# A change to a kernel

A Trainium2 kernel in Tile for eight cores. Each change is traced through the code before it is run; then its result is given, and at the end why.

## The inputs

From the reference program:

~~~python
D_MODEL = 2048
BATCH = 1
SEQ = 512
DEPTH = 1
CONV_WIDTH = D_MODEL // 2
ATTN_WIDTH = D_MODEL - CONV_WIDTH
DIFF_HEAD_DIM = 64
V_HEAD_DIM = 2 * DIFF_HEAD_DIM
N_DIFF_HEADS = ATTN_WIDTH // V_HEAD_DIM
CONV_KERNEL = 31
D_FF = -(-8 * D_MODEL // (3 * 256)) * 256
IN_WIDTH = 2 * CONV_WIDTH + 3 * ATTN_WIDTH
Q_BLOCK = 128
EPS = 1e-6
LN_EPS = 1e-5
kernel_name = "hymba_conformer_conv_diff_attn_swiglu"
_first_inputs = setup_float32
_narrow_inputs = setup_float32
~~~

The reference program's inputs, by name, type and shape, before any split over the cores:

~~~text
x: bfloat16 [1, 512, 2048]
norm1_g: bfloat16 [1, 2048]
w_in: bfloat16 [1, 2048, 5120]
conv_w: bfloat16 [1, 31, 1024]
conv_b: bfloat16 [1, 1024]
conv_ln_g: bfloat16 [1, 1024]
conv_ln_b: bfloat16 [1, 1024]
lam_q1: bfloat16 [1, 64]
lam_k1: bfloat16 [1, 64]
lam_q2: bfloat16 [1, 64]
lam_k2: bfloat16 [1, 64]
subln_g: bfloat16 [1, 128]
w_out: bfloat16 [1, 2048, 2048]
norm2_g: bfloat16 [1, 2048]
w_gate: bfloat16 [1, 2048, 5632]
w_up: bfloat16 [1, 2048, 5632]
w_down: bfloat16 [1, 5632, 2048]
final_g: bfloat16 [2048]
~~~

## The kernel

This version passes the check below. Parts that the changes do not touch are left out, as marked.

~~~python
import numpy as np
import ml_dtypes
import concourse.bass as bass
import concourse.tile as tile
from concourse import mybir
BF = mybir.dt.bfloat16
F32 = mybir.dt.float32
AF = mybir.ActivationFunctionType
OP = mybir.AluOpType
AX = mybir.AxisListType
MESH = ("core_a", "core_b", "hbm")
GROUPS = [list(range(8))]
EPS = 1e-6
LN_EPS = 1e-5
def input_shard_spec():
    return {
        "conv_w": (None, None, MESH),
        "conv_b": (None, MESH),
        "conv_ln_g": (None, MESH),
        "conv_ln_b": (None, MESH),
        "norm2_g": (None, MESH),
        "w_out": (None, None, MESH),
        "w_gate": (None, None, MESH),
        "w_up": (None, None, MESH),
        "w_down": (None, MESH, None),
    }
def _constants():
    p = np.arange(128)
    ident = np.eye(128, dtype=np.float32)
    mask = np.where(p[None, :] <= p[:, None], 0.0, -1e30).astype(np.float32)
    sel = np.zeros((128, 8, 128), np.float32)
    for r in range(8):
# ... lines 33 to 36 left out
    for g in range(8):
        rep[g, g::8] = 1.0
    grp = (p[:, None] // 8 == p[None, :] // 8).astype(np.float32) / 2048
    selb = np.zeros((128, 4, 128), np.float32)
    for i in range(4):
        selb[i, i] = 1.0
        selb[4 + i, i] = 1.0
    small = np.concatenate([ident, mask, rep, selb.reshape(128, 512)], 1).astype(ml_dtypes.bfloat16)
    return small, sel.reshape(128, 1024).astype(ml_dtypes.bfloat16), grp
def kernel(tc, ins, outs):
    nc = tc.nc
    V, A, PE, PO, SP = nc.vector, nc.scalar, nc.tensor, nc.gpsimd, nc.sync
# ... lines 49 to 65 left out
    ):
        pid = SP.partition_id()
        pidv = V.partition_id()
        w_in = o2.tile([128, 16, 5, 128], BF, name="w_in", offset=0)
        w_out = wp.tile([128, 16, 256], BF, name="w_out")
        w_g = wp.tile([128, 16, 2, 704], BF, name="w_g")
        w_m = wp.tile([128, 16, 2, 64], BF, name="w_m")
        xt = o1.tile([128, 2, 2048], BF, name="xt", offset=0)
        xown = wp.tile([128, 4, 256], BF, name="xown")
        small = wp.tile([128, 3, 128], BF, name="small")
        selb = wp.tile([8, 4, 128], BF, name="selb")
        sel = wp.tile([128, 8, 128], BF, name="sel")
        grp = wp.tile([128, 128], F32, name="grp")
        vecs = wp.tile([6, 128], BF, name="vecs")
        vecw = wp.tile([31, 128], BF, name="vecw")
        vec1 = wp.tile([16, 128], BF, name="vec1")
        lamv = wp.tile([1, 4, 64], BF, name="lamv")
        fg8 = wp.tile([8, 256], BF, name="fg8")
# ... lines 84 to 86 left out
        A.dma_start(out=small[:, 0, :], in_=d_small[:, 0:128])
        A.dma_start(out=vec1[:], in_=ins["norm1_g"][:, :].flatten().rearrange("(a b) -> a b", b=128))
        A.dma_start(out=xt[:, 1, :], in_=x[0, 128:256, :])
        A.dma_start(out=vecw[:], in_=ins["conv_w"][0, :, :])
# ... lines 91 to 101 left out
        def load_in(js, n):
            for k in range(0, 16, n):
                for j in range(js.start, js.stop):
                    SP.dma_start(out=w_in[:, k:k + n, j, :], in_=win_v[:, k:k + n, j, bass.ds(pid * 128, 128)])
        xown_v = x[0, :, :].rearrange("(t p) c -> p t c", p=128)
        SP.dma_start(out=xown[:, 2:4, :], in_=xown_v[:, 2:4, bass.ds(pid * 256, 256)])
        load_in(slice(0, 2), 4)
        load_in(slice(2, 4), 4)
        load_in(slice(4, 5), 4)
        def load_late():
            PO.memset(w_out[0:1, 0, 0:2], 0.0)
            SP.dma_start(out=w_out[:], in_=ins["w_out"][0, :, :].rearrange("(t p) c -> p t c", p=128))
            SP.dma_start(out=xown[:, 0:2, :], in_=xown_v[:, 0:2, bass.ds(pid * 256, 256)])
            load_gu(0, [0])
            load_gu(1, [0], 0, 2)
        def load_misc():
            PO.memset(sel[0:1, 0, 0:2], 0.0)
            PO.memset(grp[0:1, 0:2], 0.0)
            SP.dma_start(out=fg8[:], in_=ins["final_g"][:].rearrange("(a b) -> a b", b=256))
            SP.dma_start(out=sel[:].rearrange("p a b -> p (a b)"), in_=d_sel[:, :])
            SP.dma_start(out=grp[:], in_=d_grp[:, :])
        def load_wd(a):
            if a == 0:
                PO.memset(w_d[0:1, 0:3, 0:2], 0.0)
                SP.dma_start(out=w_d[:, 0:3, :], in_=ins["w_down"][0, 0:384, :].rearrange("(t p) c -> p t c", p=128))
                return
            PO.memset(w_d[0:1, 3:5, 0:2], 0.0)
            PO.memset(w_d5[0:1, 0, 0:2], 0.0)
            PO.memset(w_d5[64:65, 0, 0:2], 0.0)
            SP.dma_start(out=w_d[:, 3:5, :], in_=ins["w_down"][0, 384:640, :].rearrange("(t p) c -> p t c", p=128))
            wd5 = ins["w_down"][0, 640:704, :].rearrange("p (a b c) -> b p a c", a=2, b=2)
            for b in range(2):
                SP.dma_start(out=w_d5[64 * b:64 * b + 64, :, :], in_=wd5[b])
        def load_wdp():
            PO.memset(w_d5p[0:1, 0:2, 0:2], 0.0)
            PO.memset(w_d5p[64:65, 0:2, 0:2], 0.0)
            wd5 = ins["w_down"][0, 640:704, :].rearrange("p (g a b c) -> a b p g c", g=8, a=2, b=2)
            for a in range(2):
                for b in range(2):
                    SP.dma_start(out=w_d5p[64 * b:64 * b + 64, a, :].rearrange("p (g c) -> p g c", g=8), in_=wd5[a, b])
        def load_gu(q, js, lo=0, hi=4):
            for j in js:
                k0, k1 = 4 * q + lo, 4 * q + hi
                PO.memset(w_g[0:1, k0, j, 0:2], 0.0)
                SP.dma_start(out=w_g[:, k0:k1, j, :],
                             in_=ins[("w_gate", "w_up")[j]][0, 128 * k0:128 * k1, :].rearrange("(t p) c -> p t c", p=128))
        xT = o1.tile([128, 16, 256], BF, name="xT", offset=16384)
        xTb = o1.tile([128, 8, 2, 256], BF, name="xTb", offset=24576)
        xTv = [xT[:], xTb[:].rearrange("p a b c -> p (a b) c")]
        xTo = sp.tile([128, 2, 256], BF, name="xTo")
        ss_src = sp.tile([128, 2], F32, name="ss_src")
        ss_dst = sp.tile([128, 8, 2], F32, name="ss_dst")
        g1o = sp.tile([128, 2], F32, name="g1o")
        junko = sp.tile([128, 256], BF, name="junko")
        junk = o3.tile([128, 2048], BF, name="junk", offset=0)
        ssx = sp.tile([128, 4], F32, name="ssx")
        rsx = sp.tile([128, 4], F32, name="rsx")
        sv = sp.tile([128, 53], F32, name="sv")
        g1, g2, conv_b, ln_g, ln_b, subg, cw = (sv[:, 0:16], sv[:, 16:18], sv[:, 18:19], sv[:, 19:20],
                                                sv[:, 20:21], sv[:, 21:22], sv[:, 22:53])
        cwh = sp.tile([128, 31], F32, name="cwh")
        lnh = sp.tile([128, 2], F32, name="lnh")
        sub8 = sp.tile([128, 1], F32, name="sub8")
        diag = sp.tile([128, 31, 128], BF, name="diag")
        ones = sp.tile([128, 128], BF, name="ones")
        lams = sp.tile([128, 2], F32, name="lams")
        nlam = sp.tile([128, 1], F32, name="nlam")
        fg = sp.tile([128, 256], F32, name="fg")
        hpad = sp.tile([128, 542], BF, name="hpad")
        qT = sp.tile([128, 512], BF, name="qT")
        kT = sp.tile([128, 512], BF, name="kT")
        vt = sp.tile([128, 4, 128], BF, name="vt")
        H = range(2)
        mixT = [[o4.tile([128, 8, 256], BF, name=f"mixT{h}{i}", offset=8192 * h + 4096 * i) for i in range(2)] for h in H]
        hT = [o5.tile([128, 8, 2, 256], BF, name=f"hT{h}", offset=8192 * h) for h in H]
        st_src = [sp.tile([128, 4], F32, name=f"st_src{h}") for h in H]
        st_dst = [sp.tile([128, 8, 4], F32, name=f"st_dst{h}") for h in H]
        xs_src = [sp.tile([128, 2], F32, name=f"xs_src{h}") for h in H]
        xs_dst = [sp.tile([128, 8, 2], F32, name=f"xs_dst{h}") for h in H]
        avg = sp.tile([128, 2], BF, name="avg")
        mconv = [sp.tile([128, 256], BF, name=f"mconv{h}") for h in H]
        mattn = [sp.tile([128, 256], BF, name="mattn")] * 2
        hown = [sp.tile([128, 2, 256], BF, name=f"hown{h}") for h in H]
        fin_src = {}
        V.memset(ones[:], 1.0)
        V.memset(avg[:, 0:1], 1.0 / 1024)
        V.memset(avg[:, 1:2], 1.0 / 2048)
        V.memset(hpad[:, 0:30], 0.0)
        epst = sp.tile([128, 2], F32, name="epst")
        nhalf = sp.tile([128, 4], F32, name="nhalf")
        V.memset(nhalf[:], -0.5)
        def pw(o, i):
            PO.tensor_tensor(out=o, in0=i, in1=nhalf[:, 0:i.shape[1]], op=OP.pow)
        hl = sp.tile([128, 8], BF, name="hl")
        hlx = sp.tile([128, 8], BF, name="hlx")
        V.memset(hlx[:], 0.0)
        def tpf(name):
            return ptp.tile([128, 512], F32, name=name, tag="tp")
        def acc(name):
            return pacc.tile([128, 512], F32, name=name, tag="acc")
        def tps():
            return ptp.tile([128, 1024], BF, name="tpb", tag="tp")
        def scb(name):
            return psc.tile([128, 512], F32, name=name, tag="sc")
        def prep_g1():
            p = tps()
            PE.transpose(p[:, 0:16], vec1[:], ident[0:16, 0:16])
            V.tensor_copy(out=sv[:, 0:16], in_=p[:, 0:16])
        def prep_cw():
            p = tps()
            PE.transpose(p[:, 0:31], vecw[:], ident[0:31, 0:31])
            V.tensor_copy(out=sv[:, 22:53], in_=p[:, 0:31])
            V.tensor_scalar(out=cwh[:], in0=cw, scalar1=0.5, scalar2=None, op0=OP.mult)
        def prep_vec():
            p = tps()
            PE.transpose(p[:, 0:6], vecs[:], ident[0:6, 0:6])
            V.tensor_copy(out=sv[:, 16:22], in_=p[:, 0:6])
            V.tensor_scalar(out=lnh[:], in0=sv[:, 19:21], scalar1=0.5, scalar2=None, op0=OP.mult)
            V.tensor_scalar(out=sub8[:], in0=subg, scalar1=0.8, scalar2=None, op0=OP.mult)
        def prep_lam():
            pl = tpf("pl")
            PE.matmul(pl[:, 0:256], lhsT=ones[0:1, :], rhs=lamv[:].rearrange("p a b -> p (a b)"), start=True, stop=True)
            lsb = rp.tile([128, 4, 64], F32, name="lsb", tag="f32", bufs=6)
            V.tensor_copy(out=lsb[:].rearrange("p a b -> p (a b)"), in_=pl[:, 0:256])
            lamt = rp.tile([128, 4, 64], F32, name="lamt", tag="f32", bufs=6)[:, 0:2, :]
            for i in range(2):
                V.tensor_tensor(out=lamt[:, i, :], in0=lsb[:, 2 * i, :], in1=lsb[:, 2 * i + 1, :], op=OP.mult)
            V.reduce_sum(out=lams[:], in_=lamt, axis=AX.X)
            le = rp.tile([128, 2], F32, name="le")
            A.activation(out=le[:], in_=lams[:], func=AF.Exp)
            lst["le"] = le
        def prep_nlam():
            le = lst["le"]
            V.tensor_tensor(out=nlam[:], in0=le[:, 1:2], in1=le[:, 0:1], op=OP.subtract)
            V.tensor_scalar(out=nlam[:], in0=nlam[:], scalar1=-0.2, scalar2=None, op0=OP.add)
        def prep_fg():
            pf = tpf("pf")
            PE.matmul(pf[:, 0:256], lhsT=rep[0:8, :], rhs=fg8[:], start=True, stop=True)
            A.copy(out=fg[:], in_=pf[:, 0:256])
        def prep_diag(js, eng):
            for j in js:
                eng.tensor_scalar(out=diag[:, j, :], in0=ident, scalar1=cw[:, j:j + 1], scalar2=0.5, op0=OP.mult, op1=OP.mult)
        def hilo(v, n, hl):
            V.tensor_copy(out=hl[:, 0:n], in_=v)
            V.tensor_tensor(out=hl[:, 4:4 + n], in0=v, in1=hl[:, 0:n], op=OP.subtract)
        def hl_row(hl):
            p = tps()
            PE.transpose(p[0:8, 0:128], hl[:], ident)
            row = rp.tile([8, 128], BF, name="row")
            A.copy(out=row[:], in_=p[0:8, 0:128])
            return row
        def bcast(ps, row, n):
            for i in range(n):
                PE.matmul(ps[:, 128 * i:128 * i + 128], lhsT=selb[:, i, :], rhs=row[:], start=True, stop=True)
        def norm_x(t):
            A.activation(out=junk[:], in_=xt[:, t, :], func=AF.Square, accum_out=ssx[:, t:t + 1])
        def rs_x(h):
            v = rsx[:, 2 * h:2 * h + 2]
            if h == 1:
                V.reduce_sum(out=ssx[:, 2:4], in_=ss_dst[:].rearrange("p r f -> p f r"), axis=AX.X)
            V.tensor_scalar(out=v, in0=ssx[:, 2 * h:2 * h + 2], scalar1=1.0 / 2048, scalar2=EPS, op0=OP.mult, op1=OP.add)
            pw(v, v)
        def rs_xb(h):
            rs_xhl(h)
            rs_xrow()
        def rs_xhl(h):
            hilo(rsx[:, 2 * h:2 * h + 2], 2, hlx)
        def rs_xrow():
            lst["x"] = hl_row(hlx)
        def rs_x2(h):
            ps = tpf("prx")
            bcast(ps, lst["x"], 2)
            A.copy(out=rsb[:, 256 * h:256 * h + 256], in_=ps[:, 0:256])
        def xpose(t, hf):
            xpose_cp(t, hf, xpose_pe(t, hf))
        def xpose_pe(t, hf):
            p = pacc.tile([128, 1024], BF, name="xp", tag="acc")
            pv = p[:].rearrange("p (k t) -> p k t", k=8)
            for i in range(8):
                kt = 8 * hf + i
                PE.transpose(pv[:, i, :], xt[:, t, 128 * kt:128 * kt + 128], ident)
            return pv
        def xpose_cp(t, hf, pv):
            ks = slice(8 * hf, 8 * hf + 8)
            V.tensor_tensor(out=xT[:, ks, 128 * t:128 * t + 128], in0=pv,
                            in1=g1[:, ks].unsqueeze(2).to_broadcast([128, 8, 128]), op=OP.mult)
        def own_x():
            p = tps()
            for t in range(2):
                for ct in range(2):
                    PE.transpose(p[:, 256 * ct + 128 * t:256 * ct + 128 * t + 128], xown[:, 2 + t, 128 * ct:128 * ct + 128], ident)
            V.tensor_copy(out=g1o[:], in_=sv[:, bass.ds(pidv * 2, 2)])
            for ct in range(2):
                V.tensor_scalar(out=xTo[:, ct, :], in0=p[:, 256 * ct:256 * ct + 256], scalar1=g1o[:, ct:ct + 1], scalar2=None, op0=OP.mult)
            for t in range(2):
                A.activation(out=junko[:], in_=xown[:, 2 + t, :], func=AF.Square, accum_out=ss_src[:, t:t + 1])
        def own_send(cc, sem):
            inc = cc.remote_dma_broadcast_einops(xTb[:].rearrange("p a b c -> p a (b c)"), xTo[:].rearrange("p b c -> p (b c)"),
                                                 remote_sem=sem, repeat="R p f -> S p R f")
            inc += cc.remote_dma_broadcast_einops(ss_dst[:], ss_src[:], remote_sem=sem, repeat="R p f -> S p R f")
            cc.wait_inc(sem, inc, acquire=[xTb[:], ss_dst[:]])
        def in_mm(h, kt, js):
            for j in js:
                if j < 4:
                    bank, o = inp[h][j // 2], 256 * (j % 2)
                    PE.matmul(bank[:, o:o + 256], lhsT=w_in[:, kt, j, :], rhs=xTv[h][:, kt, :],
                              start=kt == 0 and j % 2 == 0, stop=kt == 15, skip_group_check=True)
                else:
                    for t in range(2):
                        ts = slice(128 * t, 128 * t + 128)
                        PE.matmul(inp[h][2][:, 128 * t:128 * t + 128], lhsT=xTv[h][:, kt, ts], rhs=w_in[:, kt, 4, :],
                                  start=kt == 0 and t == 0, stop=kt == 15, skip_group_check=True)
        def fin_ag(h):
            p = inp[h][0]
            hs = slice(256 * h, 256 * h + 256)
            gs = rp.tile([128, 256], F32, name="gs", tag="f32", bufs=6)
            V.tensor_tensor(out=gs[:], in0=p[:, 256:512], in1=rsb[:, hs], op=OP.mult)
            th = rp.tile([128, 256], F32, name="th", tag="f32", bufs=6)
            A.activation(out=th[:], in_=gs[:], func=AF.Tanh, scale=0.5)
            ar = rp.tile([128, 256], F32, name="ar", tag="f32", bufs=6)
            V.tensor_tensor(out=ar[:], in0=p[:, 0:256], in1=rsb[:, hs], op=OP.mult)
            lst["ag"] = (th, ar)
        def fin_ag_b(h):
            th, ar = lst["ag"]
            V.scalar_tensor_tensor(out=hpad[:, 30 + 256 * h:286 + 256 * h], in0=th[:], scalar=1.0, in1=ar[:],
                                   op0=OP.add, op1=OP.mult)
        def fin_qk(h):
            hs = slice(256 * h, 256 * h + 256)
            for j, dst in enumerate((qT, kT)):
                V.tensor_tensor(out=dst[:, hs], in0=inp[h][1][:, 256 * j:256 * j + 256], in1=rsb[:, hs], op=OP.mult)
        def fin_v(h):
            for t in range(2):
                g = 2 * h + t
                A.activation(out=vt[:, g, :], in_=inp[h][2][:, 128 * t:128 * t + 128], func=AF.Copy, scale=rsx[:, g:g + 1])
        inp = {}
        cst = {}
        lst = {}
        NPE = (17, 0)
        NDV = (26, 20)
        side = {}
        def conv_dve(h, lo, hi):
            if lo == NPE[h]:
                side[h] = [rp.tile([128, 256], F32, name=f"cd{i}", bufs=1) for i in range(2)]
            for j in range(lo, hi):
                cd = side[h][(j - NPE[h]) % 2]
                src = hpad[:, j + 256 * h:j + 256 * h + 256]
                if j == NPE[h]:
                    V.tensor_scalar(out=cd[:], in0=src, scalar1=cwh[:, j:j + 1], scalar2=conv_b, op0=OP.mult, op1=OP.add)
                elif j == NPE[h] + 1:
                    V.tensor_scalar(out=cd[:], in0=src, scalar1=cwh[:, j:j + 1], scalar2=None, op0=OP.mult)
                else:
                    V.scalar_tensor_tensor(out=cd[:], in0=src, scalar=cwh[:, j:j + 1], in1=cd[:], op0=OP.mult, op1=OP.add)
            if hi == NDV[h]:
                a, b = side[h]
                V.tensor_tensor(out=a[:], in0=a[:], in1=b[:], op=OP.add)
        def conv_pool(h, lo, hi):
            if lo == NDV[h]:
                side[h, 1] = rp.tile([128, 256], F32, name="cp", bufs=1)
            cp = side[h, 1]
            for j in range(lo, hi):
                src = hpad[:, j + 256 * h:j + 256 * h + 256]
                m = cp if j == NDV[h] else rp.tile([128, 256], F32, name="cm", bufs=4)
                A.activation(out=m[:], in_=src, func=AF.Copy, scale=cwh[:, j:j + 1])
                if j > NDV[h]:
                    PO.tensor_tensor(out=cp[:], in0=cp[:], in1=m[:], op=OP.add)
        def conv(h, lo, hi):
            if lo == 0:
                cst[h] = acc("pc")
            pc = cst[h]
            for j in range(lo, hi):
                PE.matmul(pc[:, 0:256], lhsT=diag[:, j, :], rhs=hpad[:, j + 256 * h:j + 256 * h + 256],
                          start=j == 0, stop=j == NPE[h] - 1)
        def conv_evac(h):
            pc = cst.get(h)
            c32 = rp.tile([128, 256], F32, name="c32", tag="f32", bufs=6)
            c16 = [rp.tile([128, 256], BF, name=f"c16{i}", bufs=1) for i in range(2)]
            if h in side:
                V.tensor_tensor(out=c32[:], in0=side[h][0][:], in1=side[h, 1][:], op=OP.add)
                if NPE[h]:
                    V.tensor_tensor(out=c32[:], in0=c32[:], in1=pc[:, 0:256], op=OP.add)
                A.activation(out=c16[1][:], in_=c32[:], func=AF.Square)
                A.copy(out=c16[0][:], in_=c32[:])
            else:
                A.activation(out=c16[1][:], in_=pc[:, 0:256], func=AF.Square, bias=conv_b)
                A.activation(out=c16[0][:], in_=pc[:, 0:256], func=AF.Identity, bias=conv_b)
                A.activation(out=c32[:], in_=pc[:, 0:256], func=AF.Identity, bias=conv_b)
            cst[h] = (c32, c16, pc)
        def conv_stats(h, cc, sem):
            c32, c16, pc = cst[h]
            ps = tpf("pst")
            for i in range(2):
                for t in range(2):
                    PE.matmul(ps[:, 2 * i + t:2 * i + t + 1], lhsT=c16[i][:, 128 * t:128 * t + 128], rhs=avg[:, 0:1], start=True, stop=True)
            V.tensor_copy(out=st_src[h][:], in_=ps[:, 0:4])
            inc = cc.remote_dma_broadcast_einops(st_dst[h][:], st_src[h][:], remote_sem=sem, repeat="R p f -> S p R f")
            cc.wait_inc(sem, inc, acquire=[st_dst[h][:]])
        def conv_ln_a(h):
            tk = rp.tile([128, 4], F32, name="tk")
            m2 = rp.tile([128, 2], F32, name="m2")
            V.reduce_sum(out=tk[:], in_=st_dst[h][:].rearrange("p r f -> p f r"), axis=AX.X)
            V.tensor_tensor(out=m2[:], in0=tk[:, 0:2], in1=tk[:, 0:2], op=OP.mult)
            V.tensor_tensor(out=m2[:], in0=tk[:, 2:4], in1=m2[:], op=OP.subtract)
            V.tensor_scalar(out=m2[:], in0=m2[:], scalar1=0.0, scalar2=LN_EPS, op0=OP.max, op1=OP.add)
            pw(tk[:, 2:4], m2[:])
            lst[h] = tk
        def conv_ln_b(h):
            tk = lst[h]
            V.scalar_tensor_tensor(out=tk[:, 0:2], in0=tk[:, 0:2], scalar=-1.0, in1=tk[:, 2:4], op0=OP.mult, op1=OP.mult)
            hilo(tk[:], 4, hl)
        def conv_ln_t(h):
            lst["row"] = hl_row(hl)
        def conv_ln_c(h):
            c32, c16, pc = cst[h]
            ps = tpf("pst3")
            bcast(ps, lst["row"], 4)
            d = rp.tile([128, 256], F32, name="d", tag="f32", bufs=6)
            V.tensor_tensor(out=d[:], in0=ps[:, 256:512], in1=c32[:], op=OP.mult)
            V.tensor_tensor(out=d[:], in0=ps[:, 0:256], in1=d[:], op=OP.add)
            lst[h] = d
        def conv_ln_d(h, cc, sem):
            d = lst[h]
            t2 = rp.tile([128, 256], F32, name="t2", tag="f32", bufs=6)
            A.activation(out=t2[:], in_=d[:], func=AF.Tanh, bias=lnh[:, 1:2], scale=lnh[:, 0:1])
            dz = rp.tile([128, 256], F32, name="dz", tag="f32", bufs=6)
            V.tensor_scalar(out=dz[:], in0=d[:], scalar1=lnh[:, 0:1], scalar2=lnh[:, 1:2], op0=OP.mult, op1=OP.add)
            d = dz
            V.scalar_tensor_tensor(out=mconv[h][:], in0=t2[:], scalar=1.0, in1=d[:], op0=OP.add, op1=OP.mult)
            inc = cc.remote_dma_broadcast_einops(mixT[h][0][:], mconv[h][:], remote_sem=sem, repeat="R p f -> S p R f")
            cc.wait_inc(sem, inc, acquire=[mixT[h][0][:]])
        ast = {}
        def scores(qt):
            scores_mm(qt)
            scores_sm(qt)
        def scores_mm(qt):
            n = 128 * (qt + 1)
            ps = [acc("s0"), acc("s1")] if qt != 2 else [scb("s0"), scb("s1")]
            for c in range(2):
                r = slice(64 * c, 64 * c + 64)
                PE.matmul(ps[c][:, 0:n], lhsT=qT[r, 128 * qt:128 * qt + 128], rhs=kT[r, 0:n], start=True, stop=False)
            for c in range(2):
                PE.matmul(ps[c][:, n - 128:n], lhsT=ident, rhs=maskt, start=False, stop=True)
            ast[qt] = ps
        def scores_sm(qt):
            ps = ast[qt]
            n = 128 * (qt + 1)
            mx = rp.tile([128, 2], F32, name="mx")
            pr = rp.tile([128, 2, 512], BF, name="pr")
            ssum = rp.tile([128, 2], F32, name="ssum")
            rc = rp.tile([128, 2], F32, name="rc")
            for c in range(2):
                V.reduce_max(out=mx[:, c:c + 1], in_=ps[c][:, 0:n], axis=AX.X)
            V.tensor_scalar(out=mx[:], in0=mx[:], scalar1=-0.125, scalar2=None, op0=OP.mult)
            for c in range(2):
                A.activation(out=pr[:, c, 0:n], in_=ps[c][:, 0:n], func=AF.Exp, bias=mx[:, c:c + 1], scale=0.125,
                             accum_out=ssum[:, c:c + 1])
            ast[qt] = (pr, rc, ssum)
        def probs(qt):
            n = 128 * (qt + 1)
            pr, rc, ssum = ast[qt]
            dgp = rp.tile([128, 128], BF, name="dgp")
            V.reciprocal(out=rc[:], in_=ssum[:])
            V.scalar_tensor_tensor(out=rc[:, 1:2], in0=rc[:, 1:2], scalar=ssum[:, 0:1], in1=nlam[:], op0=OP.mult, op1=OP.mult)
            V.tensor_scalar(out=dgp[:], in0=ident, scalar1=rc[:, 1:2], scalar2=None, op0=OP.mult)
            ast[qt] = (pr, rc, dgp)
        def pT(qt):
            pr, rc, dgp = ast[qt]
            n = qt + 1
            p = tpf("paT")
            for b in range(n):
                bs = slice(128 * b, 128 * b + 128)
                PE.matmul(p[:, bs], lhsT=pr[:, 0, bs], rhs=ident, start=True, stop=False)
                PE.matmul(p[:, bs], lhsT=pr[:, 1, bs], rhs=dgp[:], start=False, stop=True)
            aT = rp.tile([128, 4, 128], BF, name="aT")
            A.copy(out=aT[:, 0:n, :].rearrange("p a b -> p (a b)"), in_=p[:, 0:128 * n])
            ast[qt] = (aT, rc)
        def pv(qt):
# ... lines 478 to 484 left out
            if qt % 2 == 0:
                ast["so"] = rp.tile([128, 2], F32, name="so")
            so = ast["so"][:, qt % 2:qt % 2 + 1]
            jo = rp.tile([128, 128], BF, name="jo")
            on = rp.tile([128, 128], BF, name="on")
            A.activation(out=jo[:], in_=po, func=AF.Square, scale=rc[:, 0:1], accum_out=so)
            ast[qt] = (po, so, on, rc)
        def pv_rs(h):
            so = ast["so"]
            V.tensor_scalar(out=so[:], in0=so[:], scalar1=1.0 / 128, scalar2=EPS, op0=OP.mult, op1=OP.add)
            pw(so[:], so[:])
        def pvn(qt):
            po, so, on, rc = ast[qt]
            V.tensor_scalar(out=on[:], in0=po, scalar1=so, scalar2=rc[:, 0:1], op0=OP.mult, op1=OP.mult)
            ast[qt] = on
        def oT(qt):
            p = tps()
            PE.transpose(p[:, 0:128], ast[qt][:], ident)
            h, q = qt // 2, qt % 2
            V.tensor_scalar(out=mattn[h][:, 128 * q:128 * q + 128], in0=p[:, 0:128], scalar1=sub8[:], scalar2=None, op0=OP.mult)
        def attn_send(h, cc, sem):
            inc = cc.remote_dma_broadcast_einops(mixT[h][1][:], mattn[h][:], remote_sem=sem, repeat="R p f -> S p R f")
            cc.wait_inc(sem, inc, acquire=[mixT[h][1][:]])
        rst = {}
        xst = {}
        def out_proj(h, part, first):
            if first:
                rst[h] = [acc("pout"), acc("pout")]
            for ct in range(2):
                ps = rst[h][ct]
                if first:
                    for t in range(2):
                        PE.matmul(ps[:, 128 * t:128 * t + 128], lhsT=xown[:, 2 * h + t, 128 * ct:128 * ct + 128], rhs=ident,
                                  start=t == 0, stop=False, skip_group_check=True)
                for kt in range(8 * part, 8 * part + 8):
                    PE.matmul(ps[:, 0:256], lhsT=w_out[:, kt, 128 * ct:128 * ct + 128], rhs=mixT[h][part][:, kt - 8 * part, :],
                              start=False, stop=not first and kt % 8 == 7, skip_group_check=True)
        def x2_evac(h):
            pss = rst[h]
            x2 = rp.tile([128, 2, 256], BF, name="x2", bufs=1)
            sq = rp.tile([128, 2, 256], BF, name="sq", bufs=1)
            V.tensor_scalar(out=hown[h][:, 0, :], in0=pss[0][:, 0:256], scalar1=g2[:, 0:1], scalar2=None, op0=OP.mult)
            A.activation(out=hown[h][:, 1, :], in_=pss[1][:, 0:256], func=AF.Copy, scale=g2[:, 1:2])
            for ct in range(2):
                A.activation(out=sq[:, ct, :], in_=pss[ct][:, 0:256], func=AF.Square)
            for ct in range(2):
                V.tensor_copy(out=x2[:, ct, :], in_=pss[ct][:, 0:256])
            xst[h] = (x2, sq)
        def x2_send(h, cc, sem):
            xst["inc"] = cc.remote_dma_broadcast_einops(hT[h][:].rearrange("p a b c -> p a (b c)"),
                                                 hown[h][:].rearrange("p b c -> p (b c)"),
                                                 remote_sem=sem, repeat="R p f -> S p R f")
        def x2_stats(h, cc, sem):
            x2, sq = xst[h]
            inc = xst["inc"]
            ps = tpf("pxs")
            for t in range(2):
                for ct in range(2):
                    PE.matmul(ps[:, t:t + 1], lhsT=sq[:, ct, 128 * t:128 * t + 128], rhs=avg[:, 1:2], start=ct == 0, stop=ct == 1)
            A.copy(out=xs_src[h][:], in_=ps[:, 0:2])
            inc += cc.remote_dma_broadcast_einops(xs_dst[h][:], xs_src[h][:], remote_sem=sem, repeat="R p f -> S p R f")
            cc.wait_inc(sem, inc, acquire=[hT[h][:], xs_dst[h][:]])
        def x2_tok(h):
            x2, sq = xst[h]
            p = tps()
            for t in range(2):
                for ct in range(2):
                    PE.transpose(p[:, 256 * t + 128 * ct:256 * t + 128 * ct + 128], x2[:, ct, 128 * t:128 * t + 128], ident)
            V.tensor_copy(out=x2tok[:, 2 * h:2 * h + 2, :].rearrange("p a b -> p (a b)"), in_=p[:, 0:512])
        def x2_rs(h):
            tk = rp.tile([128, 2], F32, name="tkx")
            V.reduce_sum(out=tk[:], in_=xs_dst[h][:].rearrange("p r f -> p f r"), axis=AX.X)
            V.tensor_scalar(out=tk[:], in0=tk[:], scalar1=EPS, scalar2=None, op0=OP.add)
            pw(tk[:], tk[:])
            rst[h] = tk
        def x2_rs_b(h):
            x2_rs_hl(h)
            x2_rs_row()
        def x2_rs_hl(h):
            hilo(rst[h][:], 2, hlx)
        def x2_rs_row():
            xst["row"] = hl_row(hlx)
        def x2_rs_c(h):
            row = xst["row"]
            ps = tpf("pxr2")
            bcast(ps, row, 2)
            rs = rp.tile([128, 256], F32, name="rs")
            A.copy(out=rs[:], in_=ps[:, 0:256])
            rst[h] = rs
        gst = {}
        def gu(h, c):
            gu_mm(h, c)
            gu_ev(h, c)
# ... lines 578 to 590 left out
        def gu_t(t, c):
            h, o = t // 2, 128 * (t % 2)
            hv = hT[h][:].rearrange("p a b c -> p (a b) c")
            ps = acc("pgt")
            for j in range(2):
                for kt in range(16):
                    PE.matmul(ps[:, 128 * j:128 * j + 128], lhsT=w_g[:, kt, j, 128 * c:128 * c + 128], rhs=hv[:, kt, o:o + 128],
                              start=kt == 0, stop=kt == 15)
            rsl = rst[h][:, o:o + 128]
            gp, tg, up = (rp.tile([128, 256], F32, name=nm, tag="f32", bufs=6)[:, 0:128] for nm in ("gp", "tg", "up"))
            V.tensor_tensor(out=gp, in0=ps[:, 0:128], in1=rsl, op=OP.mult)
            A.activation(out=tg, in_=gp, func=AF.Tanh, scale=0.5)
            V.scalar_tensor_tensor(out=up, in0=ps[:, 128:256], scalar=0.5, in1=rsl, op0=OP.mult, op1=OP.mult)
            V.scalar_tensor_tensor(out=gp, in0=tg, scalar=1.0, in1=gp, op0=OP.add, op1=OP.mult)
            V.tensor_tensor(out=act[:, c, 128 * t:128 * t + 128], in0=gp, in1=up, op=OP.mult)
        def gu_ev(h, c):
            rs = rst[h]
            hs = slice(256 * h, 256 * h + 256)
            ps = gst[h, c]
            if c < 5:
                n, gsl, usl = 128, ps[:, 0:256], ps[:, 256:512]
                rsl = rs[:]
            else:
                n, gsl, usl = 64, ps[0:64, 0:256], ps[64:128, 0:256]
                rsl = rs[64:128, :]
            gp = rp.tile([128, 256], F32, name="gp", tag="f32", bufs=6)
            tg = rp.tile([128, 256], F32, name="tg", tag="f32", bufs=6)
            up = rp.tile([128, 256], F32, name="up", tag="f32", bufs=6)
            V.tensor_tensor(out=gp[0:n, :], in0=gsl, in1=rs[0:n, :], op=OP.mult)
            A.activation(out=tg[0:n, :], in_=gp[0:n, :], func=AF.Tanh, scale=0.5)
            if c < 5:
                V.scalar_tensor_tensor(out=up[:], in0=usl, scalar=0.5, in1=rsl, op0=OP.mult, op1=OP.mult)
            else:
                up2 = rp.tile([128, 256], F32, name="up2", bufs=1)
                V.scalar_tensor_tensor(out=up2[64:128, :], in0=usl, scalar=0.5, in1=rsl, op0=OP.mult, op1=OP.mult)
                A.copy(out=up[0:64, :], in_=up2[64:128, :])
            V.scalar_tensor_tensor(out=gp[0:n, :], in0=tg[0:n, :], scalar=1.0, in1=gp[0:n, :], op0=OP.add, op1=OP.mult)
            PO.tensor_tensor(out=act[0:n, c, hs], in0=gp[0:n, :], in1=up[0:n, :], op=OP.mult)
            if c == 5:
                A.copy(out=act[64:128, c, hs], in_=act[0:64, c, hs])
        def down(t, a, mid=None):
            ts = slice(128 * t, 128 * t + 128)
            pss = [acc("pd"), acc("pd")]
            last5 = a == 0
            split = t == 3 and a == 1
            if split:
                ph = [pss[1][:, 0:256], scb("pdh")[:, 0:256]]
            w_dp = w_d[:].rearrange("p k (g c) -> p k g c", g=8)
            def five():
                for b in range(2):
                    if split and b == 1:
                        for hc in H:
                            PE.matmul(ph[hc], lhsT=act[64:128, 5, ts], rhs=w_d5p[64:128, a, 256 * hc:256 * hc + 256],
                                      start=True, stop=False)
                        continue
                    PE.matmul(pss[b][:], lhsT=act[64 * b:64 * b + 64, 5, ts], rhs=(w_d5 if t < 3 else w_d5p)[64 * b:64 * b + 64, a, :],
                              start=not last5, stop=last5)
            if not last5:
                five()
            order = [(b, kt) for b in range(2) for kt in range(5)]
            if a == 0:
                order = [(b, kt) for b in range(2) for kt in range(4)] + [(0, 4), (1, 4)]
            for b, kt in order:
                q = 2 * a + b
                if split and b == 1:
                    continue
                w = w_d[:, kt, 512 * q:512 * q + 512] if t < 3 else w_dp[:, kt, :, 64 * q:64 * q + 64]
                PE.matmul(pss[b][:], lhsT=act[:, kt, ts], rhs=w,
                          start=last5 and kt == 0, stop=not last5 and kt == 4)
            if split:
                for hc in H:
                    for kt in range(5):
                        PE.matmul(ph[hc], lhsT=act[:, kt, ts],
                                  rhs=w_dp[:, kt, 4 * hc:4 * hc + 4, 192:256], start=False, stop=kt == 4)
            if last5:
                five()
            for b in range(2):
                q = 2 * a + b
                if split and b == 1:
                    for hc in H:
                        cs = slice(512 * q + 256 * hc, 512 * q + 256 * hc + 256)
                        V.tensor_tensor(out=part[t][:, cs], in0=ph[hc], in1=zpad[:, cs], op=OP.add)
                    continue
                o = part[t][:, 512 * q:512 * q + 512]
                if t == 3:
                    V.tensor_tensor(out=o, in0=pss[b][:], in1=zpad[:, 512 * q:512 * q + 512], op=OP.add)
                elif b == 0:
                    A.copy(out=o, in_=pss[b][:])
                else:
                    V.tensor_copy(out=o, in_=pss[b][:])
                if mid is not None and b == 0:
                    mid()
            if t < 3 and a == 1:
                dst = part[t][:, bass.ds(pidv * 256, 256)]
                V.tensor_tensor(out=dst, in0=dst, in1=x2tok[:, t, :], op=OP.add)
        def rs_send(t, cc, sem):
            inc = cc.remote_dma_broadcast_einops(rec[t][:], part[t][:], remote_sem=sem, rearrange="R (S t) (g c) -> S (t g) R c",
                                                 sizes=dict(g=8))
            cc.wait_inc(sem, inc, acquire=[rec[t][:]])
        NG = (4, 2, 2)
        NO = (0, 4, 6)
        def rs_part(a, cc, sem):
            inc = cc.remote_dma_broadcast_einops(rech[a][:], part[3][:, 256 * NO[a]:256 * (NO[a] + NG[a])], remote_sem=sem,
                                                 rearrange="R (S t) c -> S (R t) c")
            cc.wait_inc(sem, inc, acquire=[rech[a][:]])
        fst = {}
        def fin_tot(t):
            tot = rp.tile([128, 256], F32, name="tot")
            fst[t] = tot
            return tot
        def fin_sum(t, hs=H):
            tot = fst[t] if t in fst else fin_tot(t)
            for h in hs:
                cs = slice(128 * h, 128 * h + 128)
                V.reduce_sum(out=tot[:, cs], in_=rec[t][:, :, cs].rearrange("p r c -> p c r"), axis=AX.X)
        def fin_part(a):
            if a == 0:
                fst[3] = scb("pfin")
                fst[4] = acc("pfin2")
            for q in range(NG[a] // 2):
                o = fst[3][:, 64 * q + 32 * NO[a]:64 * q + 32 * NO[a] + 64] if a < 2 else fst[4][:, 0:64]
                for g in range(8):
                    PE.matmul(o, lhsT=sel[:, g, :], rhs=rech[a][:, 512 * q + 64 * g:512 * q + 64 * g + 64],
                              start=a != 1 and q == 0 and g == 0, stop=g == 7, skip_group_check=True)
        def fin_norm(t):
            fs = rp.tile([128, 1], F32, name="fs")
            fj = rp.tile([128, 256], BF, name="fj")
            src = fst[t][:, 0:256]
            A.activation(out=fj[:], in_=src, func=AF.Square, accum_out=fs[:])
            fst[t] = (src, fs)
        def fin_rs(t):
            src, fs = fst[t]
            fr = rp.tile([128, 1], F32, name="fr")
            p2 = scb("pfs")
            PE.matmul(p2[:, 0:1], lhsT=grp[:], rhs=fs[:], start=True, stop=True)
            V.tensor_scalar(out=fr[:], in0=p2[:, 0:1], scalar1=EPS, scalar2=None, op0=OP.add)
            pw(fr[:], fr[:])
            return fr
        def fin_scale(t):
            src, fs = fst[t]
            fr = fin_rs(t)
            fin_src[t] = rp.tile([128, 256], BF, name="fin_src")
            V.scalar_tensor_tensor(out=fin_src[t][:], in0=src, scalar=fr[:], in1=fg[:], op0=OP.mult, op1=OP.mult)
        def fin_out(t, a, b, eng=SP):
            eng.dma_start(out=out[0, 128 * t:128 * t + 128, :].rearrange("(r t) (g c) -> (t g) r c", r=8, g=8)[:, a:b, :],
                         in_=fin[t][:, a:b, :])
        def fin_send(ts, cc, sem):
            inc = 0
            for t in ts:
                inc += cc.remote_dma_broadcast_einops(fin[t][:], fin_src[t][:], remote_sem=sem, repeat="R p f -> S p R f")
            cc.wait_inc(sem, inc, acquire=[fin[t][:] for t in ts])
            if 2 not in ts:
                for t in ts:
                    fin_out(t, 0, 8)
        def fin_la(cc, sem):
            y = rp.tile([128, 256], BF, name="fin_src")[:, 0:192]
            fj = rp.tile([128, 256], BF, name="fj")[:, 0:192]
            V.tensor_tensor(out=y, in0=fst[3][:, 0:192], in1=fg[:, 0:192], op=OP.mult)
            A.activation(out=fj, in_=fst[3][:, 0:192], func=AF.Square, accum_out=fs3[:, 0:1])
            inc = cc.remote_dma_broadcast_einops(yall[0][:], y, remote_sem=sem, repeat="R p f -> S p R f")
            cc.wait_inc(sem, inc, acquire=[yall[0][:]])
        def fin_lb(cc, sem, sr):
            y = rp.tile([128, 256], BF, name="fin_src")[:, 0:64]
            fj = rp.tile([128, 256], BF, name="fj")[:, 0:64]
            A.activation(out=fj, in_=fst[4][:, 0:64], func=AF.Square, accum_out=fs3[:, 1:2])
            V.tensor_tensor(out=y, in0=fst[4][:, 0:64], in1=fg[:, 192:256], op=OP.mult)
            inc = cc.remote_dma_broadcast_einops(yall[1][:], y, remote_sem=sem, repeat="R p f -> S p R f")
            cc.wait_inc(sem, inc, acquire=[yall[1][:]])
            p2 = scb("pfs")
            for i in range(2):
                PE.matmul(p2[:, 0:1], lhsT=grp[:], rhs=fs3[:, i:i + 1], start=i == 0, stop=i == 1)
            sd = rp.tile([128, 1], F32, name="sd")
            A.activation(out=sd[:], in_=p2[:, 0:1], func=AF.Sqrt, bias=epst[:, 0:1])
            fin_out(2, 0, 8, A)
            fr = rp.tile([128, 1], F32, name="fr")
            V.reciprocal(out=fr[:], in_=sd[:])
            inc = cc.remote_dma_broadcast_einops(frall[:], fr[:], remote_sem=sr, repeat="R p f -> S p R f")
            cc.wait_inc(sr, inc, acquire=[frall[:]])
            for h in range(4):
                for r in (2 * h, 2 * h + 1):
                    for i, cs in enumerate((slice(0, 192), slice(192, 256))):
                        if r % 2 and (i or r == 5):
                            A.activation(out=fin[3][:, r, cs], in_=yall[i][:, r, :], func=AF.Copy, scale=frall[:, r, :])
                        else:
                            (PO if r in (3, 7) else V).tensor_scalar(out=fin[3][:, r, cs], in0=yall[i][:, r, :], scalar1=frall[:, r, :], scalar2=None, op0=OP.mult)
                fin_out(3, 2 * h, 2 * h + 2)
        E = mybir.EngineType
        with tc.manual_schedule(engines={E.PE, E.DVE, E.Activation, E.Pool}):
            outs1 = [b[:] for h in H for b in (*mixT[h], hT[h], st_dst[h], xs_dst[h])] + [xTb[:], ss_dst[:]]
            with tc.collective(replica_groups=GROUPS, shared_outs=outs1, sems=9) as cc:
                S = cc.sems
                def dummies(n):
                    w = tpf("warm")
                    for _ in range(n):
                        PE.matmul(w[:, 0:128], lhsT=ones[:], rhs=ones[:], start=True, stop=True)
                dummies(24)
                xp = [xpose_pe(0, 0)]
                prep_g1()
                xp.append(xpose_pe(0, 1))
                xpose_cp(0, 0, xp[0])
                xpose_cp(0, 1, xp[1])
                prep_cw()
                norm_x(0)
                dummies(12)
                xpose(1, 0)
                xpose(1, 1)
                norm_x(1)
                dummies(16)
                rsb = o3.tile([128, 512], F32, name="rsb", offset=4096)
                inp1 = [scb("pvA"), acc("pagA"), acc("pqkA")]
                inp[0] = (inp1[1], inp1[2], inp1[0])
                ga, qk, vv = (0, 1), (2, 3), (4,)
                prep_diag(range(4), PO)
                rs_x(0)
                prep_diag(range(4, 16), PO)
                prep_diag(range(16, 17), V)
                inp1 = [scb("pagB"), None, None]
                inp[1] = inp1
                for kt in range(16):
                    in_mm(0, kt, ga)
                    if kt == 5:
                        own_x()
                    if kt == 9:
                        rs_xb(0)
                        own_send(cc, S[8])
                        prep_vec()
                    if kt == 11:
                        prep_lam()
                    if kt == 13:
                        rs_x2(0)
                fin_ag(0)
                fin_ag_b(0)
                for kt in range(7):
                    in_mm(0, kt, qk)
                conv_dve(0, 17, 26)
                conv_pool(0, 26, 31)
                prep_nlam()
                conv(0, 0, 17)
                conv_evac(0)
                rs_x(1)
                for kt in range(7, 12):
                    in_mm(0, kt, qk)
                for kt in range(5):
                    in_mm(1, kt, ga)
                for kt in range(12, 16):
                    in_mm(0, kt, qk)
                rs_xhl(1)
                fin_qk(0)
                for kt in range(5, 6):
                    in_mm(1, kt, ga)
                conv_stats(0, cc, S[0])
                load_late()
                for kt in range(6, 8):
                    in_mm(1, kt, ga)
                rs_xrow()
                scores_mm(0)
                scores_mm(1)
                scores_sm(0)
                rs_x2(1)
                conv_ln_a(0)
                for kt in range(5):
# ... lines 852 to 903 left out
                x2_stats(0, cc, S[3])
                load_gu(3, [0], 2, 4)
                for q in range(4):
                    load_gu(q, [1])
                fin_qk(1)
                conv_dve(1, 9, 14)
                inp1[2] = scb("pvB")
                for kt in range(16):
                    in_mm(1, kt, (4,))
                fin_v(1)
                act = o3.tile([128, 6, 512], BF, name="act", offset=0)
                x2tok = o3.tile([128, 4, 256], BF, name="x2tok", offset=6144)
                part = [o2.tile([128, 2048], BF, name=f"part{t}", offset=4096 * t) for t in range(4)]
                zpad = o2.tile([128, 2048], BF, name="zpad", offset=16384)
                w_d = o1.tile([128, 5, 2048], BF, name="w_d", offset=0)
                w_d5 = o1.tile([128, 2, 512], BF, name="w_d5", offset=20480)
                w_d5p = o1.tile([128, 2, 512], BF, name="w_d5p", offset=22528)
                x2_rs(0)
                conv_pool(1, 28, 31)
                scores_mm(3)
                scores_mm(2)
                scores_sm(3)
                x2_rs_hl(0)
                scores_sm(2)
                gu_mm(0, 0, [0])
                conv_dve(1, 14, 16)
                probs(3)
                probs(2)
                conv_dve(1, 16, 20)
                x2_rs_row()
                gu_mm(0, 1, [0])
                x2_rs_c(0)
                pT(3)
                pT(2)
                conv_evac(1)
                gu_mm(0, 2, [0])
                conv_stats(1, cc, S[4])
                load_wd(0)
                pv(2)
                pv(3)
                pv_rs(1)
                gu_mm(0, 0, [1])
                conv_ln_a(1)
                pvn(2)
                pvn(3)
                gu_ev(0, 0)
                conv_ln_b(1)
                gu_mm(0, 1, [1])
                oT(2)
                conv_ln_t(1)
                gu_ev(0, 1)
                gu_mm(0, 2, [1])
                oT(3)
                attn_send(1, cc, S[6])
                conv_ln_c(1)
                conv_ln_d(1, cc, S[5])
                load_wd(1)
                load_misc()
                gu_mm(0, 3, [0])
                gu_ev(0, 2)
                gu_mm(0, 3, [1])
                x2_tok(0)
                V.memset(zpad[:], 0.0)
                gu_ev(0, 3)
                out_proj(1, 1, True)
                out_proj(1, 0, False)
                x2_evac(1)
                x2_send(1, cc, S[7])
                for q in range(4):
                    for j in range(2):
                        PO.tensor_copy(out=w_m[:, 4 * q:4 * q + 4, j, :], in_=w_g[:, 4 * q:4 * q + 4, j, 640:704])
                gu_mm(0, 4, [0])
                x2_stats(1, cc, S[7])
                x2_tok(1)
                gu_mm(0, 4, [1])
                prep_fg()
                x2_rs(1)
                gu_ev(0, 4)
                gu_mm(0, 5)
                x2_rs_hl(1)
                gu_mm(1, 5, ks=range(8))
                x2_rs_row()
                gu_ev(0, 5)
                V.tensor_copy(out=zpad[:].rearrange("p (q g c) -> p q g c", q=4, g=8)[:, :, bass.ds(pidv, 1), :],
                              in_=x2tok[:, 3, :].rearrange("p (q g c) -> p q g c", q=4, g=1))
                V.memset(epst[:, 0:1], EPS)
            rec = [o4.tile([128, 8, 256], BF, name=f"rec{t}", offset=4096 * t) for t in range(3)]
            rech = [o4.tile([128, 256 * NG[a]], BF, name=f"rech{a}", offset=12288 + 512 * NO[a]) for a in range(3)]
            fin = [o1.tile([128, 8, 256], BF, name=f"fin{t}", offset=24576 + 4096 * t) for t in range(2)]
            fin += [o5.tile([128, 8, 256], BF, name=f"fin{t}", offset=8192 * (t - 2)) for t in range(2, 4)]
            yall = [o5.tile([128, 8, 192], BF, name="yalla", offset=4096), o5.tile([128, 8, 64], BF, name="yallb", offset=7168)]
            fs3 = sp.tile([128, 2], F32, name="fs3")
            frall = sp.tile([128, 8, 1], F32, name="frall")
            outs2 = [b[:] for b in rec + rech + fin[0:3] + yall + [frall]]
            with tc.collective(replica_groups=GROUPS, shared_outs=outs2, sems=11) as cc:
                S = cc.sems
                gu_mm(1, 5, ks=range(8, 16))
                x2_rs_c(1)
                gu_ev(1, 5)
                down(0, 0)
                down(0, 1)
                rs_send(0, cc, S[0])
                load_wdp()
                down(1, 0)
                down(1, 1)
                rs_send(1, cc, S[1])
                fin_sum(0)
                fin_norm(0)
                gu(1, 0)
                fin_scale(0)
                gu_t(2, 1)
                fin_sum(1)
                fin_norm(1)
                gu_t(2, 2)
                gu_t(2, 3)
                gu_t(2, 4)
                fin_scale(1)
                down(2, 0)
                down(2, 1)
                rs_send(2, cc, S[2])
                fin_send([0, 1], cc, S[5])
                gu_t(3, 1)
                fin_sum(2)
                fin_norm(2)
                gu_t(3, 2)
                gu_t(3, 3)
                fin_scale(2)
                fin_send([2], cc, S[6])
                gu_t(3, 4)
                A.activation(out=epst[:, 1:2], in_=epst[:, 0:1], func=AF.Sqrt)
                down(3, 0)
                rs_part(0, cc, S[3])
                down(3, 1, lambda: rs_part(1, cc, S[4]))
                rs_part(2, cc, S[9])
                fin_part(0)
                fin_part(1)
                fin_la(cc, S[7])
                fin_part(2)
                fin_lb(cc, S[10], S[8])
~~~

## The check

Each version is built for the chip and then run in the instruction-level simulator with its race detector on. The run must end, and the outputs must be finite and agree with the reference within bounds. A version can fail by a data race, a semaphore race, a deadlock, NaN or inf, wrong values, a read of memory that it has not written, or a refusal by the build. The simulator fills memory that was never written with NaN and refuses most reads of bytes that still belong to an earlier tile. Tile gives a tile its slot at its first write; tiles of one tag take their slots in the order in which the code first writes them, while other ready work may be reordered; a deadlock over slots is found when the kernel is built. The race detector takes semaphore waits and drains, with what follows from them, as order. Queue order serves between TensorE's matmuls and transposes, except in the row-tile case below; on another engine it does not order a compute instruction's write after an earlier compute instruction's read, whatever the distance. It also counts as data races, when nothing orders them, two engines on one PSUM bank and 32-partition quadrant, reads included; two matmuls from different row tiles of one tiling mode into one bank and quadrant; and two Pool instructions in which different Q7 cores both read or both write the same 16 partitions, the cores being counted from each operand's start partition. A wait on an engine's compute instruction covers its earlier compute instructions. Most reads of SBUF or PSUM bytes last written under another tensor's name are refused, padding included.

## Change 1, to the kernel above

~~~diff
--- before.py
+++ after.py
@@ -757,13 +757,11 @@
             inc = cc.remote_dma_broadcast_einops(yall[1][:], y, remote_sem=sem, repeat="R p f -> S p R f")
             cc.wait_inc(sem, inc, acquire=[yall[1][:]])
             p2 = scb("pfs")
-            for i in range(2):
-                PE.matmul(p2[:, 0:1], lhsT=grp[:], rhs=fs3[:, i:i + 1], start=i == 0, stop=i == 1)
-            sd = rp.tile([128, 1], F32, name="sd")
-            A.activation(out=sd[:], in_=p2[:, 0:1], func=AF.Sqrt, bias=epst[:, 0:1])
+            for i in (2, 0, 1):
+                PE.matmul(p2[:, 0:1], lhsT=grp[:], rhs=fs3[:, i:i + 1], start=i == 2, stop=i == 1)
             fin_out(2, 0, 8, A)
             fr = rp.tile([128, 1], F32, name="fr")
-            V.reciprocal(out=fr[:], in_=sd[:])
+            pw(fr[:], p2[:, 0:1])
             inc = cc.remote_dma_broadcast_einops(frall[:], fr[:], remote_sem=sr, repeat="R p f -> S p R f")
             cc.wait_inc(sr, inc, acquire=[frall[:]])
             for h in range(4):
@@ -986,13 +984,13 @@
                 gu_ev(0, 5)
                 V.tensor_copy(out=zpad[:].rearrange("p (q g c) -> p q g c", q=4, g=8)[:, :, bass.ds(pidv, 1), :],
                               in_=x2tok[:, 3, :].rearrange("p (q g c) -> p q g c", q=4, g=1))
-                V.memset(epst[:, 0:1], EPS)
             rec = [o4.tile([128, 8, 256], BF, name=f"rec{t}", offset=4096 * t) for t in range(3)]
             rech = [o4.tile([128, 256 * NG[a]], BF, name=f"rech{a}", offset=12288 + 512 * NO[a]) for a in range(3)]
             fin = [o1.tile([128, 8, 256], BF, name=f"fin{t}", offset=24576 + 4096 * t) for t in range(2)]
             fin += [o5.tile([128, 8, 256], BF, name=f"fin{t}", offset=8192 * (t - 2)) for t in range(2, 4)]
             yall = [o5.tile([128, 8, 192], BF, name="yalla", offset=4096), o5.tile([128, 8, 64], BF, name="yallb", offset=7168)]
-            fs3 = sp.tile([128, 2], F32, name="fs3")
+            fs3 = sp.tile([128, 3], F32, name="fs3")
+            V.memset(fs3[:, 2:3], EPS * 256.0)
             frall = sp.tile([128, 8, 1], F32, name="frall")
             outs2 = [b[:] for b in rec + rech + fin[0:3] + yall + [frall]]
             with tc.collective(replica_groups=GROUPS, shared_outs=outs2, sems=11) as cc:
@@ -1030,7 +1028,6 @@
                 fin_scale(2)
                 fin_send([2], cc, S[6])
                 gu_t(3, 4)
-                A.activation(out=epst[:, 1:2], in_=epst[:, 0:1], func=AF.Sqrt)
                 down(3, 0)
                 rs_part(0, cc, S[3])
                 down(3, 1, lambda: rs_part(1, cc, S[4]))
~~~

### Trace

1. The diff, hunk by hunk.
 - Hunk 1, in `fin_lb`: the two matmuls into `p2[:, 0:1]` become three over `i in (2, 0, 1)`, with `start=i == 2` and `stop=i == 1`. The tile `sd` (pool `rp`, tag `sd`) and its Sqrt activation with bias `epst[:, 0:1]` go. `V.reciprocal(out=fr[:], in_=sd[:])` becomes `pw(fr[:], p2[:, 0:1])`. `p2` is a PSUM tile from `scb`, tag `sc`.
 - Hunk 2, between the two collectives: `V.memset(epst[:, 0:1], EPS)` goes. `fs3` grows from [128, 2] to [128, 3] F32, and `V.memset(fs3[:, 2:3], EPS * 256.0)` is added.
 - Hunk 3, before `down(3, 0)`: the Sqrt activation from `epst[:, 0:1]` to `epst[:, 1:2]` goes.

2. The arithmetic of the new matmuls. `grp = (p[:, None] // 8 == p[None, :] // 8).astype(np.float32) / 2048` has 8 nonzero rows in each column, each 1/2048. Trip i=2 with `start=True` gives 8 * (1e-6 * 256) / 2048 = 1e-6 in every output partition, which is EPS. Trip i=0 adds the mean contribution of columns 0..191, and trip i=1 that of columns 192..255, with `stop=True`. Is EPS counted wrongly or twice? The removed path added it as the Sqrt bias, and that path is gone, so it enters once. The value in `p2[:, 0:1]` is mean square plus EPS, and raising it to -0.5 equals the former reciprocal of the square root. The numbers agree.

3. The accumulation flags. The first matmul issued is i=2 and carries the start flag. By the Trainium skill's PSUM page, that flag clears the has_written bits of the bank and the later matmuls accumulate. The three go to one address in one bank, full 128 rows, from one TensorE queue. The group is well formed; `start` on i=2 and `stop` on i=1 match the tuple's first and last element.

4. Who writes `fs3` before it is read? Column 2 is written by `V.memset(fs3[:, 2:3], EPS * 256.0)`, after the tile's creation and ahead of the second collective. Column 0 is written in `fin_la` by `accum_out=fs3[:, 0:1]`, column 1 in `fin_lb` by `accum_out=fs3[:, 1:2]`, ahead of the matmuls. Could the tile's slot be a problem because the first write is now the memset? `fs3` is a named tile of `sp` with its own name as tag, so no other tile shares it. The three columns are disjoint bytes, and the matmuls' dependencies on Vector and ScalarE writes are made by Tile. All three columns are written under the name `fs3` first.

5. The removed `epst` writes. The reads of `epst` in the printed lines were `bias=epst[:, 0:1]` in `fin_lb` and `in_=epst[:, 0:1]` in the main body. Both are deleted with the memset. Does any printed read remain? None appears: `fin_rs` uses the immediate `scalar2=EPS`, and so do `rs_x`, `pv_rs` and `x2_rs`. The tile `epst` is left allocated and unused, and nothing reads its bytes.

6. The removed waits. The Sqrt activation waited on the TensorE matmuls and read `p2`; the reciprocal then waited on ScalarE. Now the single reader of `p2` is the instruction inside `pw`. `fin_out(2, 0, 8, A)` remains on the Activation queue and loses only its place behind the Sqrt; its source `fin[2]` is acquired by `fin_send([2], cc, S[6])`, whose `wait_inc` names `fin[t][:]`. No order needed by that DMA came from the Sqrt.

7. The engine of the new instruction. The helper reads:
 `def pw(o, i): PO.tensor_tensor(out=o, in0=i, in1=nhalf[:, 0:i.shape[1]], op=OP.pow)`
 and `PO` is bound by `V, A, PE, PO, SP = nc.vector, nc.scalar, nc.tensor, nc.gpsimd, nc.sync`. So `pw(fr[:], p2[:, 0:1])` issues a Pool tensor_tensor with `out=fr[:]` [128, 1] in pool `rp`, `in0=p2[:, 0:1]` [128, 1], `in1=nhalf[:, 0:1]` [128, 1]. Shapes agree, all F32.
 Where does `in0` live? `p2 = scb("pfs")`, and `scb` returns `psc.tile([128, 512], F32, name=name, tag="sc")`. The declaration of `psc` is among the omitted lines, but the same `p2` is the output of `PE.matmul(p2[:, 0:1], ...)`, and TensorE writes only PSUM. So `in0` is a PSUM operand on the Pool engine.

8. Does the chip allow that? The Trainium skill's PSUM page says that GpSimd can neither read nor write PSUM, that it has no PSUM ports, and that a GpSimd operation with a PSUM operand fails the back end's verifier. Could the engine be moved? `nc.gpsimd` names it outright, so there is no choice of engine as with `nc.any`.

9. The other uses of `pw`, as a test of whether this access differs from them. `rs_x` calls `pw(v, v)` with `v` in `rsx`, an `sp` tile. `conv_ln_a` calls `pw(tk[:, 2:4], m2[:])`, both `rp`. `pv_rs` uses `so`, `x2_rs` uses `tk`, and `fin_rs` first does `V.tensor_scalar(out=fr[:], in0=p2[:, 0:1], ...)` and then `pw(fr[:], fr[:])`. Each of these has an SBUF input; `fin_rs` brings the PSUM value across on VectorE before Pool touches it. The changed call is the one place where `i` is the PSUM tile. The fault of step 7 therefore stands on every schedule and every core, since it is a property of the instruction.

10. The remaining places. `fr` has the same tag and shape as in `fin_rs`, and its consumer `cc.remote_dma_broadcast_einops(frall[:], fr[:], remote_sem=sr, ...)` is unchanged, as is `cc.wait_inc(sr, inc, acquire=[frall[:]])`. Semaphore counts do not move. The Pool operations on `fin[3]` for r in (3, 7) read `yall` and `frall`, both SBUF, and come after the acquire. `fs3` grows by 4 bytes in a partition, too little to call for a sum. These close.

11. Weighing. The mean, the EPS fold, the accumulation group and the initialisation of `fs3` all hold up. The single fault is the Pool tensor_tensor with `in0=p2[:, 0:1]` in PSUM. It is certain and is met when the instruction is built or verified, before any run could expose a race or a value. The forecast is a refusal by the build over an operand that the engine cannot reach.

Verdict before the run: the build refuses it (chance of passing: 3 in 100).

### Result

The version was refused by the build.

~~~text
ValueError: I-2097 (InstTensorTensor): ins[0], tensor 'pfs_2091', is in PSUM, which the Pool engine (nc.gpsimd) cannot read or write, and the compiler refuses it. Issue this instruction on nc.vector or nc.scalar, or give it a tensor in SBUF
~~~

## Trying a fix

Step 7 found this fault and step 8 its refusal. The message's `ins[0]`, tensor `'pfs_2091'`, is `p2 = scb("pfs")`, and I-2097 is the Pool `tensor_tensor` that `pw(fr[:], p2[:, 0:1])` issues. The repair needs a Vector copy into `fr` first.

~~~diff
--- before.py
+++ after.py
@@ -762,5 +762,6 @@
             fin_out(2, 0, 8, A)
             fr = rp.tile([128, 1], F32, name="fr")
-            pw(fr[:], p2[:, 0:1])
+            V.tensor_copy(out=fr[:], in_=p2[:, 0:1])
+            pw(fr[:], fr[:])
             inc = cc.remote_dma_broadcast_einops(frall[:], fr[:], remote_sem=sr, repeat="R p f -> S p R f")
             cc.wait_inc(sr, inc, acquire=[frall[:]])
~~~

VectorE may read PSUM, and Pool then finds both inputs in SBUF, the in-place form that `fin_rs` already uses. EPS still enters once, through column 2 of `fs3`, and no semaphore count or tile is added. What remains is a fault that the refusal hid: the memset between the two collectives, the unused `epst`, or left-out lines. The tile `fs3` grows by only 4 bytes in a partition, so passing is likely. Chance of passing: 91 in 100.

The patched version passed the check.

The run confirms that the Vector copy into `fr` ended the refusal and that the three-matmul group, the folded EPS and the memset of `fs3[:, 2:3]` pass together; none was tested alone, and the patched version was not run on a chip. The patch cures the fault for the check. It gives up only the direct step from `p2` to Pool. The copy need not be on VectorE, as the text before the run has it: ScalarE can read PSUM too. No other printed `pw` call takes a PSUM operand.

## Why change 1 failed

The deciding rule comes from the message and equally from the Trainium skill's PSUM page: GpSimd cannot read or write PSUM. Before the change, the ScalarE Sqrt read `p2` and put its result in `sd`, so the next operand was already in SBUF. Removing that activation removed the evacuation with it.

On a chip. The build refuses this version, so no program exists and nothing reaches a chip.

The trace in hindsight. Steps 7 and 8 decided it, and step 9 confirmed it by contrast with `fin_rs`. Recounted: 8 * 256e-6 / 2048 = 1e-6, so step 2's EPS stands; `fs3` grows by 4 bytes a partition, as step 10 says. Step 5 misquotes two helpers: `fin_rs` and `x2_rs` pass EPS as `scalar1=EPS` with `scalar2=None`, and `rs_x` and `pv_rs` have `scalar2=EPS`; its conclusion stands, since all four use an immediate and none reads `epst`. Step 1 puts the removed `V.memset(epst[:, 0:1], EPS)` between the two collectives, while it was the last line inside the first; of the lines that hunk 2 touches with a memset, only the new one on `fs3` lies between them. Neither slip touches the forecast. Step 7 noted that the declaration of `psc` is left out and rested on the matmul output instead; the message settles that doubt. The build stopped before any run of the failing version, so the three-matmul group, the fold of EPS and the first write of `fs3` first ran in the patched version, which kept all three and passed. It also passed with `epst` still declared and without a printed use. Step 5 calls that tile left allocated, but Tile gives a slot at the first write, and no printed line writes `epst` any more.

To carry over. When a change deletes the ScalarE or VectorE instruction that read a matmul's output and passes that output to a helper, open the helper and check which engine it issues on, since a Pool instruction cannot take a PSUM operand.
